# A change to a kernel

A Trainium2 kernel in Tile. Each change is traced through the code before it is run; then its result is given, and at the end why.

## The inputs

From the reference program:

~~~python
D_MODEL = 1024
BATCH = 1
SEQ = 256
DEPTH = 2
D_CONV = D_MODEL
CONV_GROUPS = 8
SHORT_CONV_K = 3
D_RNN = D_MODEL
RNN_HEADS = 4
RNN_HEAD_DIM = D_RNN // RNN_HEADS
RNN_CONV_K = 4
LRU_C = 8.0
N_BRANCH = 2
D_FF = 2816
D_IN = 3 * D_CONV + 2 * D_RNN + N_BRANCH * D_MODEL
SPLITS = (D_CONV, 2 * D_CONV, 3 * D_CONV, 3 * D_CONV + D_RNN, 3 * D_CONV + 2 * D_RNN)
ALPHA = (2.0 * DEPTH) ** 0.25
BETA = (8.0 * DEPTH) ** -0.25
LN_EPS = 1e-5
kernel_name = "hybrid_shortconv_rglru_macaron_deepnorm"
_drawn_inputs = setup_inputs
def setup_inputs(seed: int = 0) -> dict:
    key = jax.random.key(seed)
    ks = jax.random.split(key, 20)
    f32 = jnp.float32
    nrm = lambda k, shape, scale: jax.random.normal(k, shape, f32) * scale
    x = jax.random.normal(ks[0], (BATCH, SEQ, D_MODEL), f32)
    w_in = nrm(ks[1], (DEPTH, D_MODEL, D_IN), D_MODEL ** -0.5)
    b_merge = nrm(ks[2], (DEPTH, N_BRANCH * D_MODEL), 0.1)
    sc_w = nrm(ks[3], (DEPTH, SHORT_CONV_K, D_CONV), SHORT_CONV_K ** -0.5)
    rc_w = nrm(ks[4], (DEPTH, RNN_CONV_K, D_RNN), RNN_CONV_K ** -0.5)
    rc_b = nrm(ks[5], (DEPTH, D_RNN), 0.02)
    rg_w = nrm(ks[6], (DEPTH, 2, RNN_HEADS, RNN_HEAD_DIM, RNN_HEAD_DIM), RNN_HEAD_DIM ** -0.5)
    rg_b = nrm(ks[7], (DEPTH, 2, D_RNN), 0.1)
    u = jax.random.uniform(ks[8], (DEPTH, D_RNN), f32, 0.9, 0.999)
    s_a = u ** (1.0 / LRU_C)
    a_param = jnp.log(s_a) - jnp.log1p(-s_a)
    w_out_conv = nrm(ks[9], (DEPTH, D_CONV, D_MODEL), D_CONV ** -0.5)
    w_out_rnn = nrm(ks[10], (DEPTH, D_RNN, D_MODEL), D_RNN ** -0.5)
    w_o = nrm(ks[11], (DEPTH, D_MODEL, D_MODEL), BETA * D_MODEL ** -0.5)
    ffn_w1 = nrm(ks[12], (DEPTH, 2, D_MODEL, 2 * D_FF), D_MODEL ** -0.5)
    ffn_w2 = nrm(ks[13], (DEPTH, 2, D_FF, D_MODEL), BETA * D_FF ** -0.5)
    ln_g = 1.0 + nrm(ks[14], (DEPTH, 3, D_MODEL), 0.02)
    ln_b = nrm(ks[15], (DEPTH, 3, D_MODEL), 0.02)
    return {"x": x, "w_in": w_in, "b_merge": b_merge, "sc_w": sc_w, "rc_w": rc_w,
            "rc_b": rc_b, "rg_w": rg_w, "rg_b": rg_b, "a_param": a_param,
            "w_out_conv": w_out_conv, "w_out_rnn": w_out_rnn, "w_o": w_o,
            "ffn_w1": ffn_w1, "ffn_w2": ffn_w2, "ln_g": ln_g, "ln_b": ln_b}
def setup_inputs(seed=0):
    import zlib
    import numpy as np
    out = dict(_drawn_inputs(seed))
    spreads = {}
    factors = {'b_merge': 5.035, 'rc_b': 3.927, 'rg_b': 8.0}
    for name, (base, spread) in spreads.items():
        noise = np.random.default_rng([zlib.crc32(name.encode()), seed]).standard_normal(out[name].shape)
        drawn = base * np.exp(spread * noise) if base else spread * noise
        out[name] = __import__('jax').numpy.asarray(drawn.astype(out[name].dtype))
    for name, factor in factors.items():
        out[name] = (out[name] * factor).astype(out[name].dtype)
    return out
~~~

## The kernel

This version passes the check below.

~~~python
import math
from contextlib import ExitStack, nullcontext
import concourse.bass as bass
import concourse.tile as tile
from concourse import mybir
from concourse.masks import make_identity
from concourse._compat import with_exitstack
F32 = mybir.dt.float32
F32R = mybir.dt.float32r
AF = mybir.ActivationFunctionType
ALU = mybir.AluOpType
P = 128
NBUF = 6
NRAW = 4
NSLOT = 14
LAG = 3
LOOK = 6
WARM = 8
NFILL = 2
AHEAD = 400
MIX = [
    (t.rstrip("0123"), int(t[-1]) if t[-1].isdigit() else 0)
    for t in (
        "c0 x0 v0 x1 x2 x3 rg0 c1 rg1 b0 v1 rg2 b1 rg3 sqrt c2 v2 b2 c3 v3 b3 lru0 gb0 lru1 "
        "wc0 wc1 wc2 lru2 wc3 ga0 ga1 lru3 ga2 ga3 y0 y1 y2 y3 gb1 gb2 gb3 wr0 wr1 wr2 wr3"
    ).split()
]
class Unit:
    def __init__(self, srcs, shape):
        self.srcs, self.shape = srcs, shape
@with_exitstack
def trunk_kernel(
    ctx: ExitStack,
    tc: tile.TileContext,
    x: bass.AP,
    w_in: bass.AP,
    b_merge: bass.AP,
    sc_w: bass.AP,
    rc_w: bass.AP,
    rc_b: bass.AP,
    rg_w: bass.AP,
    rg_b: bass.AP,
    a_param: bass.AP,
    w_out_conv: bass.AP,
    w_out_rnn: bass.AP,
    w_o: bass.AP,
    ffn_w1: bass.AP,
    ffn_w2: bass.AP,
    ln_g: bass.AP,
    ln_b: bass.AP,
    out: bass.AP,
):
    nc = tc.nc
    _, S, D = x.shape
    DEPTH = w_in.shape[0]
    DFF = ffn_w2.shape[2]
    NT = S // P
    KD = D // P
    KF = DFF // P
    NPF = KF // 2
    ALPHA = (2.0 * DEPTH) ** 0.25
    EPS = 1e-5
    GC = math.sqrt(2.0 / math.pi)
    NPAIR = KD // 2
    const = ctx.enter_context(tc.tile_pool(name="const", bufs=1))
    praw = ctx.enter_context(tc.tile_pool(name="praw", bufs=NRAW))
    phi = ctx.enter_context(tc.tile_pool(name="phi", bufs=NBUF))
    plo = ctx.enter_context(tc.tile_pool(name="plo", bufs=NBUF))
    act = ctx.enter_context(tc.tile_pool(name="act", bufs=NSLOT))
    small = ctx.enter_context(tc.tile_pool(name="small", bufs=4))
    pw = ctx.enter_context(tc.tile_pool(name="pw", bufs=8, space=bass.MemoryType.PSUM))
    def slot(name, dt=F32):
        return act.tile([P, 2, S], dt, tag="s", name=name)
    def bank(name):
        return pw.tile([P, 512], F32, tag="w", name=name)
    def f(ap):
        return ap.bitcast(F32)
    ident = const.tile([P, P], F32, name="ident")
    xtok = const.tile([P, NT, D], F32, name="xtok")
    xh = const.tile([P, KD, S], F32R, name="xh")
    xl = const.tile([P, KD, S], F32R, name="xl")
    yh = const.tile([P, KD * S + 128], F32R, name="yh")
    yl = const.tile([P, KD * S + 128], F32R, name="yl")
    gB = const.tile([P, D], F32, name="gB")
    bB = const.tile([P, D], F32, name="bB")
    NV = 13 * KD
    O_BM, O_SC, O_RC, O_RB, O_RG, O_A = 0, 2 * KD, 5 * KD, 9 * KD, 10 * KD, 12 * KD
    vec = const.tile([P, DEPTH, NV], F32, name="vec")
    hbm = const.tile([P, DEPTH, 2 * KD], F32, name="hbm")
    hrg = const.tile([P, DEPTH, 2 * KD], F32, name="hrg")
    sp2 = const.tile([P, DEPTH, KD], F32, name="sp2")
    tiny = const.tile([P, 1], F32, name="tiny")
    mhalf = const.tile([P, 1], F32, name="mhalf")
    def load_x(hh):
        for t in range(NT):
            cols = slice(hh * 512, (hh + 1) * 512)
            nc.sync.dma_start(out=xtok[:, t, cols], in_=x[0, t * P : (t + 1) * P, cols])
    rows = []
    def load_vectors():
        r = slot("rows")[:NV, :, :P]
        for src, o, n in (
            (b_merge, O_BM, 2 * KD),
            (sc_w.rearrange("l k d -> l (k d)"), O_SC, 3 * KD),
            (rc_w.rearrange("l k d -> l (k d)"), O_RC, 4 * KD),
            (rc_b, O_RB, KD),
            (rg_b.rearrange("l k d -> l (k d)"), O_RG, 2 * KD),
            (a_param, O_A, KD),
        ):
            nc.sync.dma_start(out=r[o : o + n], in_=src.rearrange("l (r p) -> r l p", p=P))
        rows.extend(r[:, l, :] for l in range(DEPTH))
    def vectors_pe():
        ps = bank("vps")
        for l in range(DEPTH):
            nc.tensor.transpose(ps[:, l * NV : (l + 1) * NV], rows[l], ident[:NV, :NV])
        nc.scalar.copy(vec.rearrange("p l v -> p (l v)"), ps[:, : DEPTH * NV])
    def vectors_post():
        nc.vector.tensor_scalar_mul(hbm, vec[:, :, O_BM : O_BM + 2 * KD], 0.5)
        nc.vector.tensor_scalar_mul(hrg, vec[:, :, O_RG : O_RG + 2 * KD], 0.5)
        a = vec[:, :, O_A : O_A + KD]
        shp = [P, DEPTH, KD]
        t = {n: const.tile(shp, F32, name=f"sp_{n}") for n in ("na", "e", "base", "d", "q", "acc")}
        nc.vector.scalar_tensor_tensor(t["na"], a, -1.0, a, op0=ALU.mult, op1=ALU.min)
        nc.gpsimd.memset(t["base"], math.e)
        nc.gpsimd.tensor_tensor(t["e"], t["base"], t["na"], op=ALU.pow)
        nc.vector.tensor_scalar_add(t["d"], t["e"], 2.0)
        nc.vector.reciprocal(t["d"], t["d"])
        nc.vector.tensor_mul(t["d"], t["d"], t["e"])
        nc.vector.tensor_mul(t["q"], t["d"], t["d"])
        nc.vector.tensor_scalar_mul(t["acc"], t["q"], 1.0 / 19)
        for n in (17, 15, 13, 11, 9, 7, 5, 3):
            nc.vector.scalar_tensor_tensor(
                t["acc"], t["acc"], 1.0 / n, t["q"], op0=ALU.add, op1=ALU.mult
            )
        nc.vector.scalar_tensor_tensor(t["acc"], t["acc"], 1.0, t["d"], op0=ALU.add, op1=ALU.mult)
        nc.vector.tensor_scalar(t["na"], a, -1.0, 0.0, op0=ALU.mult, op1=ALU.max)
        nc.vector.scalar_tensor_tensor(
            t["na"], t["acc"], 2.0, t["na"], op0=ALU.mult, op1=ALU.add
        )
        nc.vector.tensor_scalar_mul(sp2, t["na"], 2.0)
    units = []
    last_mm = [None]
    gate = [None, 0]
    def unit(srcs, shape):
        units.append(Unit(srcs, shape))
        return units[-1]
    def unit_a(w, c0):
        return unit([(0, w[:, c0 : c0 + 256].rearrange("(k p) c -> p k c", p=P))], (KD, 256))
    def unit_b(w, q):
        return unit([(0, w[q * 256 : (q + 1) * 256, :].rearrange("(k p) c -> p k c", p=P))], (2, D))
    def unit_half(parts, h):
        n = 512 // len(parts)
        srcs = []
        for i, (w, c0) in enumerate(parts):
            s = w[h * 512 : (h + 1) * 512, c0 : c0 + n].rearrange("(k p) c -> p k c", p=P)
            srcs.append((i * n, s))
        return unit(srcs, (4, 512))
    def load_unit(u, parts=1):
        u.raw = praw.tile([P, 2048], F32, tag="raw", name="raw")
        u.hi = phi.tile([P, 2048], F32R, tag="hi", name="hi")
        u.lo = plo.tile([P, 2048], F32R, tag="lo", name="lo")
        view = lambda t: t.rearrange("p (a b) -> p a b", b=u.shape[-1])
        u.h, u.l = view(u.hi), view(u.lo)
        n = u.shape[0] // parts
        for i in range(parts):
            ks = slice(i * n, (i + 1) * n)
            for c0, src in u.srcs:
                u.load = nc.sync.dma_start(out=view(u.raw)[:, ks, c0 : c0 + src.shape[-1]], in_=src[:, ks])
    def high(u, i=0, parts=1, copy=None):
        part = slice(i * 2048 // parts, (i + 1) * 2048 // parts)
        (copy or nc.scalar.copy)(u.hi[:, part], u.raw[:, part])
    def low(u, i=0, parts=1):
        part = slice(i * 2048 // parts, (i + 1) * 2048 // parts)
        with tc.issue_after(gate[0]) if gate[1] else nullcontext():
            nc.vector.tensor_sub(u.lo[:, part], u.raw[:, part], f(u.hi[:, part]))
        gate[1] = max(gate[1] - 1, 0)
    def emit_unit(u):
        load_unit(u)
        high(u)
        low(u)
    def mm(ps, lhs, rhs, first, last):
        last_mm[0] = nc.tensor.matmul(ps, lhs, rhs, start=first, stop=last).ins
        return last_mm[0]
    def mm_cols(ps, u, c, xs, first=True, last=True):
        for k, ah, al in xs:
            mm(ps, u.h[:, k, c : c + P], ah, first and k == xs[0][0], False)
        for k, ah, al in xs:
            mm(ps, u.h[:, k, c : c + P], al, False, False)
        for k, ah, al in xs:
            mm(ps, u.l[:, k, c : c + P], ah, False, last and k == xs[-1][0])
    def row(t, k, n, shift=0):
        return t[:, shift + k * S : shift + (k + n) * S]
    def split(name, v, j=NPAIR, shift=0):
        if j < NPAIR:
            h, lo = (row(t, 2 * j, 2, shift).rearrange("p (a b) -> p a b", b=S) for t in (yh, yl))
        else:
            h, lo = slot(name + "h", F32R), slot(name + "l", F32R)
        nc.scalar.copy(h, v)
        nc.vector.tensor_sub(lo, v, f(h))
        return h, lo
    steps = []
    def step(pe=None, post=None, free=0, need=()):
        steps.append((pe, post, free, need))
    def x_pairs():
        return [(k, xh[:, k, :], xl[:, k, :]) for k in range(KD)]
    def warm_up(n):
        ps = bank("warm")
        for i in range(n):
            nc.tensor.matmul(ps, warm[:, :P], warm, start=True, stop=True)
    def turn(t, hh):
        ps = bank("xT")
        for i in range(4):
            c = 4 * hh + i
            nc.tensor.transpose(ps[:, i * P : (i + 1) * P], xtok[:, t, c * P : (c + 1) * P], ident)
        v = ps.rearrange("p (k s) -> p k s", s=P)
        dh = xh[:, 4 * hh : 4 * hh + 4, t * P : (t + 1) * P]
        dl = xl[:, 4 * hh : 4 * hh + 4, t * P : (t + 1) * P]
        nc.scalar.copy(dh, v)
        return dl, v, dh
    def rest(dl, v, dh):
        return nc.vector.tensor_sub(dl, v, f(dh))
    def transpose_x(t, hh):
        return rest(*turn(t, hh))
    def load_gb(l, n, behind):
        with tc.issue_after(behind.load.ins):
            nc.sync.dma_start(out=gB, in_=ln_g[l, n : n + 1, :].broadcast_to([P, D]))
            nc.sync.dma_start(out=bB, in_=ln_b[l, n : n + 1, :].broadcast_to([P, D]))
    def layer_norm(t, acc, c, last):
        st = small.tile([P, len(acc), 6], F32, tag="st", name="st")
        mv = small.tile([P, 2], F32, tag="mv", name="mv")
        rs = small.tile([P, 1], F32, tag="rs", name="rs")
        z = xtok[:, t, :]
        for i, (c0, n, ps) in enumerate(acc):
            zc = z[:, c0 : c0 + n]
            nc.vector.scalar_tensor_tensor(zc, ps, c, zc, op0=ALU.mult, op1=ALU.add)
            nc.vector.bn_stats(st[:, i, :], zc)
        nc.vector.bn_aggr(mv, st)
        nc.vector.tensor_scalar_add(rs, mv[:, 1:2], EPS)
        nc.gpsimd.tensor_tensor(rs, rs, mhalf, op=ALU.pow)
        for hh in range(2):
            s_ = slice(hh * 512, (hh + 1) * 512)
            nc.vector.scalar_tensor_tensor(z[:, s_], z[:, s_], mv[:, 0:1], gB[:, s_], op0=ALU.subtract, op1=ALU.mult)
            nc.vector.scalar_tensor_tensor(z[:, s_], z[:, s_], rs, bB[:, s_], op0=ALU.mult, op1=ALU.add)
            if last:
                nc.sync.dma_start(out=out[0, t * P : (t + 1) * P, s_], in_=z[:, s_])
            elif t == 0:
                transpose_x(t, hh)
    def form_b(us, stat, c, l, n, last):
        Q = len(us)
        cuts = [[(0, 512), (512, 512)] for _ in range(NT)]
        if last:
            cuts[NT - 1] = [(0, 512), (512, 256), (768, 256)]
        acc = {}
        def pe(q, t, i):
            c0, n_ = cuts[t][i]
            if q == 0:
                acc[t, i] = bank("acc")[:, :n_]
            for kk in range(2):
                sh, sl = stat(q, kk, t)
                wh, wl = us[q].h[:, kk, c0 : c0 + n_], us[q].l[:, kk, c0 : c0 + n_]
                mm(acc[t, i], sh, wh, q == 0 and kk == 0, False)
                mm(acc[t, i], sl, wh, False, False)
                mm(acc[t, i], sh, wl, False, q == Q - 1 and kk == 1)
        for q in range(Q - LAG):
            step(lambda q=q: [pe(q, t, i) for t in range(NT) for i in range(len(cuts[t]))],
                 (lambda: load_gb(l, n, us[0])) if q == 0 else None, 1, [us[q]])
        for t in range(NT):
            for i in range(len(cuts[t])):
                for q in range(Q - LAG, Q):
                    free = int(last and t == NT - 1 and i == len(cuts[t]) - 1)
                    step(lambda q=q, t=t, i=i: pe(q, t, i), None, free, [us[q]])
            def norm(t=t):
                with tc.high_priority(offset=AHEAD):
                    layer_norm(t, [(*cuts[t][i], acc[t, i]) for i in range(len(cuts[t]))], c, last)
            step(None, norm)
    def filler(us, post, tokens_first):
        ps, behind = {}, [None]
        nb = len(us) // 2
        def pe(t, b, h, lo_=0, hi_=3):
            if h == 0 and lo_ == 0:
                ps[t, b] = bank("fill")
            u, p_, o = us[2 * b + h], ps[t, b], t * P
            ks = [4 * h + kk for kk in range(4)]
            for n, (x_, w_) in list(enumerate(((xh, u.h), (xl, u.h), (xh, u.l))))[lo_:hi_]:
                for kk, k in enumerate(ks):
                    ins = mm(p_, x_[:, k, o : o + P], w_[:, kk, :], n == 0 and k == 0, n == 2 and k == KD - 1)
            behind[0] = ins
        def turn_second():
            with tc.high_priority(offset=AHEAD), tc.issue_after(behind[0]):
                transpose_x(1, 0)
                gate[:] = [transpose_x(1, 1).ins, LAG]
        def opening():
            for t in range(NT):
                ps[t, 0] = bank("fill")
            def go(h, i, act, w, last=False):
                for t in range(NT):
                    for kk in (2 * i, 2 * i + 1):
                        k = 4 * h + kk
                        first = act is xh and w is us[0].h and k == 0
                        mm(ps[t, 0], act[:, k, t * P : (t + 1) * P], w[:, kk, :], first, last and k == KD - 1)
            with tc.manual_schedule(engines={nc.tensor.engine, nc.scalar.engine, nc.vector.engine}):
                warm_up(WARM)
                xs = [turn(t, 0) for t in range(NT)]
                warm_up(WARM // 2 - 1)
                rest(*xs[0])
                for h in range(2):
                    u = us[h]
                    for i in range(2):
                        high(u, i, 2, nc.vector.tensor_copy if h + i == 0 else None)
                        go(h, i, xh, u.h)
                        if h + i == 0:
                            rest(*xs[1])
                        if (h, i) == (0, 1):
                            xs = [turn(t, 1) for t in range(NT)]
                        if h == 1 and i == 0:
                            for x_ in xs:
                                rest(*x_)
                        low(u, i, 2)
                        go(h, i, xl, u.h)
                        go(h, i, xh, u.l, last=True)
        order = [(t, b, h) for t in range(NT) for b in range(nb) for h in range(2)]
        if not tokens_first:
            step(opening, lambda: [post(t, 0, ps[t, 0]) for t in range(NT)], 2, us[:2])
            order = [(t, b, h) for b in range(1, nb) for h in range(2) for t in range(NT)]
        for i, (t, b, h) in enumerate(order):
            if tokens_first and i == len(order) // 2 - 1:
                step(lambda t=t, b=b, h=h: pe(t, b, h, 0, 2))
                step(turn_second, None, LAG)
                step(lambda t=t, b=b, h=h: pe(t, b, h, 2, 3), lambda t=t, b=b: post(t, b, ps[t, b]), 0, [us[2 * b + h]])
                continue
            step(lambda t=t, b=b, h=h: pe(t, b, h), (lambda t=t, b=b: post(t, b, ps[t, b])) if h == 1 else None,
                 int(t == 1), [us[2 * b + h]])
        step(None, lambda: nc.scalar.mul(xtok, xtok, ALPHA))
    def ffn(l, i, n, last):
        w1, w2 = ffn_w1[l, i], ffn_w2[l, i]
        hs = {}
        opens = (l, i) == (0, 0)
        nfill = NFILL if opens else 1
        fill = [unit_half([(w1, 256 * b), (w1, DFF + 256 * b)], h) for b in range(nfill) for h in range(2)]
        ga, up = {}, {}
        for j in range(nfill, NPF):
            ga[j] = unit_a(w1, 256 * j)
            up[j] = unit_a(w1, DFF + 256 * j)
        us = [unit_b(w2, q) for q in range(NPF)]
        def swish(g, u, shape, name):
            v = slot(name)
            o = v.rearrange("p a b -> p (a b)")[:, : shape]
            nc.scalar.activation(o, g, AF.Tanh, scale=0.5)
            nc.vector.scalar_tensor_tensor(o, o, 1.0, g, op0=ALU.add, op1=ALU.mult)
            nc.vector.tensor_mul(o, o, u)
            return v
        tok = {}
        def post_fill(t, b, ps):
            tok[t, b] = swish(ps[:, 0:256], ps[:, 256:512], 256, "hf")
        filler(fill, post_fill, not opens)
        def fill_transposes(b):
            ps = bank("hT")
            h, lo = slot("h0h", F32R), slot("h0l", F32R)
            for t in range(NT):
                v = tok[t, b].rearrange("p a b -> p (a b)")
                for c in range(2):
                    with tc.issue_after(last_mm[0]):
                        nc.tensor.transpose(
                            ps[:, c * S + t * P : c * S + (t + 1) * P], v[:, c * P : (c + 1) * P], ident
                        )
            p3 = ps.rearrange("p (c s) -> p c s", s=S)
            nc.scalar.copy(h, p3)
            nc.vector.tensor_sub(lo, p3, f(h))
            hs[b] = h, lo
        banks = {}
        def pe(j, which, u):
            b = bank("gu")
            banks[j, which] = b
            for c in range(2):
                mm_cols(b[:, c * S : (c + 1) * S], u, c * P, x_pairs())
        def post(j):
            v = swish(banks[j, 0], banks[j, 1], 512, "hv")
            hs[j] = split("h", v, j - 5 if 5 <= j < 9 else NPAIR, 16)
        for j in range(nfill, NPF):
            step(lambda j=j: pe(j, 0, ga[j]), None, 1, [ga[j]])
            if 1 <= j - nfill <= nfill:
                step(lambda b=j - nfill - 1: fill_transposes(b))
            step(lambda j=j: pe(j, 1, up[j]), lambda j=j: post(j), 1, [up[j]])
        form_b(us, lambda q, kk, t: [v[:, kk, t * P : (t + 1) * P] for v in hs[q]], 0.25, l, n, last)
    def mixer(l, n):
        w = w_in[l]
        fill = [unit_half([(w, 3 * D)], h) for h in range(2)]
        cols = {"c": (w, D), "v": (w, 2 * D), "b": (w, 0), "x": (w, 3 * D), "y": (w, 4 * D), "ga": (w, 5 * D), "gb": (w, 6 * D),
                "wc": (w_out_conv[l], 0), "wr": (w_out_rnn[l], 0)}
        U = {}
        for key, j in MIX:
            if key in cols and (key, j) not in (("x", 0), ("x", 1)):
                U[key, j] = unit_a(cols[key][0], cols[key][1] + 256 * j)
            elif (key, j) == ("rg", 0):
                for g in range(2):
                    U["rg", g] = unit(
                        [(0, rg_w[l, g].rearrange("h (i p) j -> p (h i) j", p=P))], (2 * NPAIR, 256)
                    )
        us = [unit_b(w_o[l], q) for q in range(NPAIR)]
        V = lambda o, c: vec[:, l, o + c : o + c + 1]
        T = {}
        B = {}
        def post_fill(t, b, ps):
            T["xt", t, b] = slot("xt").rearrange("p a b -> p (a b)")
            nc.scalar.copy(T["xt", t, b], ps)
        filler(fill, post_fill, True)
        def x_transposes(j):
            B["x", j] = bank("x")
            for c in range(2):
                for t in range(NT):
                    o = (j % 2) * 256 + c * P
                    with tc.issue_after(last_mm[0]):
                        nc.tensor.transpose(
                            B["x", j][:, c * S + t * P : c * S + (t + 1) * P], T["xt", t, j // 2][:, o : o + P], ident
                        )
        def proj(key, j):
            b = bank(key)
            B[key, j] = b
            for c in range(2):
                mm_cols(b[:, c * S : (c + 1) * S], U[key, j], c * P, x_pairs())
        def ch(b, c):
            return b[:, c * S : (c + 1) * S]
        def post_x(j):
            ps, xc = B["x", j], slot("xc")
            for c in range(2):
                g = 2 * j + c
                nc.scalar.activation(
                    xc[:, c, :], ch(ps, c), AF.Identity, scale=V(O_RC + 3 * KD, g), bias=V(O_RB, g)
                )
                for d in (1, 2, 3):
                    nc.vector.scalar_tensor_tensor(
                        xc[:, c, d:], ch(ps, c)[:, : S - d], V(O_RC + (3 - d) * KD, g), xc[:, c, d:],
                        op0=ALU.mult, op1=ALU.add,
                    )
            T["xc", j] = xc
            with tc.high_priority(offset=AHEAD):
                T["xs", j] = split("xc", xc, j)
        def post_c(j):
            T["cs", j] = slot("cs")
            nc.scalar.copy(T["cs", j].rearrange("p a b -> p (a b)"), B["c", j])
        def post_v(j):
            cv, o = T["cs", j], slot("cvc")
            flat = cv.rearrange("p a b -> p (a b)")
            nc.vector.tensor_mul(flat, flat, B["v", j])
            for c in range(2):
                g = 2 * j + c
                nc.scalar.activation(o[:, c, :], cv[:, c, :], AF.Copy, scale=V(O_SC + 2 * KD, g))
                for d in (1, 2):
                    nc.vector.scalar_tensor_tensor(
                        o[:, c, d:], cv[:, c, : S - d], V(O_SC + (2 - d) * KD, g), o[:, c, d:],
                        op0=ALU.mult, op1=ALU.add,
                    )
            T["cvc", j] = o
        def post_b(j):
            o = T["cvc", j].rearrange("p a b -> p (a b)")
            nc.vector.tensor_mul(o, o, B["b", j])
            T["yc", j] = split("yc", T["cvc", j], j)
        def rg(g, hd):
            b = bank("rg")
            B["rg", g] = b
            h, lo = T["xs", hd]
            for c in range(2):
                mm_cols(ch(b, c), U["rg", g], c * P, [(2 * hd + i, h[:, i, :], lo[:, i, :]) for i in range(2)])
        def post_rg(hd):
            ti, s = slot("ti"), slot("s")
            for c in range(2):
                ck = 2 * hd + c
                nc.scalar.activation(
                    ti[:, c, :], ch(B["rg", 0], c), AF.Tanh, scale=0.5, bias=hrg[:, l, ck : ck + 1]
                )
            for c in range(2):
                ck = 2 * hd + c
                nc.scalar.activation(
                    s[:, c, :], ch(B["rg", 1], c), AF.Tanh, scale=0.5, bias=hrg[:, l, KD + ck : KD + ck + 1]
                )
            for c in range(2):
                ck = 2 * hd + c
                sp = sp2[:, l, ck : ck + 1]
                nc.scalar.activation(s[:, c, :], s[:, c, :], AF.Tanh, scale=sp, bias=sp)
            xc = T["xc", hd]
            nc.vector.scalar_tensor_tensor(xc, ti, 1.0, xc, op0=ALU.add, op1=ALU.mult)
            T["s", hd] = s
        def sqrt_all():
            for hd in range(NPAIR):
                T["y", hd] = slot("y")
                nc.scalar.activation(T["y", hd], T["s", hd], AF.Sqrt, bias=tiny)
        def lru(hd):
            s, y, e = T["s", hd], T["y", hd], T["xc", hd]
            d, q, a = slot("d"), slot("q"), slot("a")
            nc.scalar.activation(q, y, AF.Square)
            nc.vector.scalar_tensor_tensor(d, s, 1.0, y, op0=ALU.add, op1=ALU.mult)
            nc.vector.reciprocal(d, d)
            nc.vector.tensor_add(q, q, s)
            nc.vector.tensor_mul(q, q, d)
            nc.scalar.activation(a, q, AF.Square)
            nc.vector.scalar_tensor_tensor(a, s, 1.0, a, op0=ALU.add, op1=ALU.mult)
            nc.scalar.activation(a, a, AF.Copy, scale=-0.5, bias=1.0)
            nc.vector.tensor_mul(q, q, e)
            nc.vector.tensor_copy(q[:, :, 0:1], e[:, :, 0:1])
            for c in range(2):
                nc.vector.tensor_tensor_scan(d[:, c, :], a[:, c, :], q[:, c, :], 0.0, op0=ALU.mult, op1=ALU.add)
            T["h", hd] = d
        def post_y(j):
            ps, v = B["y", j], slot("gv")
            o = v.rearrange("p a b -> p (a b)")
            nc.scalar.activation(o, ps, AF.Square)
            nc.scalar.activation(o, o, AF.Copy, scale=0.044715, bias=1.0)
            nc.vector.tensor_mul(o, o, ps)
            nc.scalar.activation(o, o, AF.Tanh, scale=GC)
            nc.vector.scalar_tensor_tensor(o, o, 1.0, ps, op0=ALU.add, op1=ALU.mult)
            nc.vector.tensor_mul(v, v, T["h", j])
            T["yr", j] = split("yr", v, j)
        def gate(key, j, o):
            t = slot(key)
            for c in range(2):
                ck = o + 2 * j + c
                nc.scalar.activation(
                    t[:, c, :], ch(B[key, j], c), AF.Tanh, scale=0.5, bias=hbm[:, l, ck : ck + 1]
                )
            T[key, j] = t
        def out_proj(key, src, j):
            b = bank(key)
            B[key, j] = b
            xs = [(k, row(yh, k, 1), row(yl, k, 1)) for k in range(KD)]
            for c in range(2):
                for part in (xs,) if src == "yc" else (xs[: KD - 2], xs[KD - 2 :]):
                    mm_cols(ch(b, c), U[key, j], c * P, part, part[0][0] == 0, part[-1][0] == KD - 1)
        def post_wc(j):
            T["ya", j] = slot("ya")
            nc.scalar.copy(T["ya", j].rearrange("p a b -> p (a b)"), B["wc", j])
        def post_ga(j):
            gate("ga", j, 0)
            y = T["ya", j]
            nc.vector.scalar_tensor_tensor(y, T["ga", j], 1.0, y, op0=ALU.add, op1=ALU.mult)
        def post_gb(j):
            gate("gb", j, KD)
        def post_wr(j):
            m = T["gb", j]
            t = m.rearrange("p a b -> p (a b)")
            nc.vector.scalar_tensor_tensor(t, t, 1.0, B["wr", j], op0=ALU.add, op1=ALU.mult)
            nc.vector.scalar_tensor_tensor(m, m, 0.25, T["ya", j], op0=ALU.mult, op1=ALU.add)
            T["m", j] = split("m", m)
        post = {"x": post_x, "c": post_c, "v": post_v, "b": post_b, "rg": post_rg, "y": post_y, "wc": post_wc,
                "ga": post_ga, "gb": post_gb, "wr": post_wr}
        for key, j in MIX:
            after = lambda key=key, j=j: post[key](j)
            if key == "sqrt":
                step(None, sqrt_all)
            elif key == "lru":
                step(None, lambda j=j: lru(j))
            elif key == "x" and j < 2:
                step(lambda j=j: x_transposes(j), after)
            elif key == "rg":
                step(lambda j=j: (rg(0, j), rg(1, j)), after, 2 * int(j == NPAIR - 1), [U["rg", 0], U["rg", 1]])
            elif key in ("wc", "wr"):
                src = {"wc": "yc", "wr": "yr"}[key]
                step(lambda key=key, j=j, src=src: out_proj(key, src, j), after, 1, [U[key, j]])
            else:
                step(lambda key=key, j=j: proj(key, j), after, 1, [U[key, j]])
        form_b(us, lambda q, kk, t: [v[:, kk, t * P : (t + 1) * P] for v in T["m", q]], 0.5, l, n, False)
    for l in range(DEPTH):
        ffn(l, 0, 0, False)
        mixer(l, 1)
        ffn(l, 1, 2, l == DEPTH - 1)
    nc.scalar.preload_act_table(AF.Tanh)
    make_identity(nc, ident)
    warm = act.tile([P, 2 * S], F32R, tag="s", name="warm")
    nc.vector.memset(f(warm), 1.0)
    nc.vector.memset(tiny, 1e-30)
    nc.vector.memset(mhalf, -0.5)
    for hh in range(2):
        load_x(hh)
        load_unit(units[hh], 2)
    done, freed = 2, 0
    for i, (pe, post, free, need) in enumerate(steps):
        while i and done < min(len(units), freed + LOOK):
            emit_unit(units[done])
            done += 1
            if done == 4:
                load_vectors()
        if pe:
            pe()
        if post:
            post()
        freed += free
        if i == 2:
            vectors_pe()
            vectors_post()
_INS = ["x", "w_in", "b_merge", "sc_w", "rc_w", "rc_b", "rg_w", "rg_b", "a_param",
        "w_out_conv", "w_out_rnn", "w_o", "ffn_w1", "ffn_w2", "ln_g", "ln_b"]
_OUTS = [((1, 256, 1024), "float32")]
def kernel(**inputs):
    import numpy as _np
    import concourse.bacc as _bacc
    import concourse.tile as _tile
    from concourse import mybir as _mybir
    from concourse.bass_utils import run_bass_kernel_spmd as _run
    nc = _bacc.Bacc("TRN2", target_bir_lowering=False, num_devices=1)
    arrays, args = {}, []
    for name in _INS:
        a = _np.ascontiguousarray(inputs[name])
        arrays[f"in_{name}_dram"] = a
        args.append(nc.dram_tensor(f"in_{name}_dram", a.shape, _mybir.dt.from_np(a.dtype), kind="ExternalInput").ap())
    for i, (shape, dtype) in enumerate(_OUTS):
        dt = _mybir.dt.from_np(_np.dtype(dtype))
        args.append(nc.dram_tensor(f"out_{i}_dram", shape, dt, kind="ExternalOutput").ap())
    with _tile.TileContext(nc) as tc:
        trunk_kernel(tc, *args)
    r = _run(nc, [arrays], core_ids=[0])
    got = tuple(r.results[0][f"out_{i}_dram"] for i in range(len(_OUTS)))
    return got[0]
~~~

## The check

Each version is built for the chip and then run in the instruction-level simulator with its race detector on. The run must end, and the outputs must be finite and agree with the reference within bounds. A version can fail by a data race, a semaphore race, a deadlock, NaN or inf, wrong values, a read of memory that it has not written, or a refusal by the build. The simulator fills memory that was never written with NaN and refuses most reads of bytes that still belong to an earlier tile. Tile gives a tile its slot at its first write; tiles of one tag take their slots in the order in which the code first writes them, while other ready work may be reordered; a deadlock over slots is found when the kernel is built.

## Change 1, to the kernel above

~~~diff
--- before.py
+++ after.py
@@ -11,8 +11,10 @@
 ALU = mybir.AluOpType
 P = 128
 NBUF = 6
-NRAW = 4
-NSLOT = 14
+NRAW = 3
+NSLOT = 15
+PAD = 128
+OFF = 112
 LAG = 3
 LOOK = 6
 WARM = 8
@@ -21,13 +23,13 @@
 MIX = [
     (t.rstrip("0123"), int(t[-1]) if t[-1].isdigit() else 0)
     for t in (
-        "c0 x0 v0 x1 x2 x3 rg0 c1 rg1 b0 v1 rg2 b1 rg3 sqrt c2 v2 b2 c3 v3 b3 lru0 gb0 lru1 "
-        "wc0 wc1 wc2 lru2 wc3 ga0 ga1 lru3 ga2 ga3 y0 y1 y2 y3 gb1 gb2 gb3 wr0 wr1 wr2 wr3"
+        "c0 x0 x1 v0 x2 x3 rg0 c1 rg1 b0 v1 rg2 b1 rg3 sqrt c2 v2 b2 c3 v3 b3 lru0 lru1 "
+        "wc0 wc1 wc2 lru2 wc3 ga0 ga1 lru3 ga2 ga3 y0 y1 y2 y3 gb2 gb3 gb0 gb1 wr0 wr1 wr2 wr3"
     ).split()
 ]
 class Unit:
     def __init__(self, srcs, shape):
-        self.srcs, self.shape = srcs, shape
+        self.srcs, self.shape, self.off = srcs, shape, 0
 @with_exitstack
 def trunk_kernel(
     ctx: ExitStack,
@@ -153,11 +155,13 @@
         for i, (w, c0) in enumerate(parts):
             s = w[h * 512 : (h + 1) * 512, c0 : c0 + n].rearrange("(k p) c -> p k c", p=P)
             srcs.append((i * n, s))
-        return unit(srcs, (4, 512))
+        u = unit(srcs, (4, 512))
+        u.off = OFF
+        return u
     def load_unit(u, parts=1):
         u.raw = praw.tile([P, 2048], F32, tag="raw", name="raw")
-        u.hi = phi.tile([P, 2048], F32R, tag="hi", name="hi")
-        u.lo = plo.tile([P, 2048], F32R, tag="lo", name="lo")
+        u.hi = phi.tile([P, 2048 + PAD], F32R, tag="hi", name="hi")[:, u.off : u.off + 2048]
+        u.lo = plo.tile([P, 2048 + PAD], F32R, tag="lo", name="lo")[:, u.off : u.off + 2048]
         view = lambda t: t.rearrange("p (a b) -> p a b", b=u.shape[-1])
         u.h, u.l = view(u.hi), view(u.lo)
         n = u.shape[0] // parts
@@ -244,7 +248,7 @@
                 nc.sync.dma_start(out=out[0, t * P : (t + 1) * P, s_], in_=z[:, s_])
             elif t == 0:
                 transpose_x(t, hh)
-    def form_b(us, stat, c, l, n, last):
+    def form_b(us, stat, c, l, n, last, between=None):
         Q = len(us)
         cuts = [[(0, 512), (512, 512)] for _ in range(NT)]
         if last:
@@ -263,6 +267,8 @@
         for q in range(Q - LAG):
             step(lambda q=q: [pe(q, t, i) for t in range(NT) for i in range(len(cuts[t]))],
                  (lambda: load_gb(l, n, us[0])) if q == 0 else None, 1, [us[q]])
+            if q == 1 and between:
+                step(between)
         for t in range(NT):
             for i in range(len(cuts[t])):
                 for q in range(Q - LAG, Q):
@@ -340,7 +346,8 @@
         for j in range(nfill, NPF):
             ga[j] = unit_a(w1, 256 * j)
             up[j] = unit_a(w1, DFF + 256 * j)
-        us = [unit_b(w2, q) for q in range(NPF)]
+        qs = list(range(nfill, NPF - LAG)) + list(range(nfill)) + list(range(NPF - LAG, NPF))
+        us = [unit_b(w2, q) for q in qs]
         def swish(g, u, shape, name):
             v = slot(name)
             o = v.rearrange("p a b -> p (a b)")[:, : shape]
@@ -377,18 +384,19 @@
             hs[j] = split("h", v, j - 5 if 5 <= j < 9 else NPAIR, 16)
         for j in range(nfill, NPF):
             step(lambda j=j: pe(j, 0, ga[j]), None, 1, [ga[j]])
-            if 1 <= j - nfill <= nfill:
-                step(lambda b=j - nfill - 1: fill_transposes(b))
             step(lambda j=j: pe(j, 1, up[j]), lambda j=j: post(j), 1, [up[j]])
-        form_b(us, lambda q, kk, t: [v[:, kk, t * P : (t + 1) * P] for v in hs[q]], 0.25, l, n, last)
+        def first_blocks():
+            for b in range(nfill):
+                fill_transposes(b)
+        form_b(us, lambda q, kk, t: [v[:, kk, t * P : (t + 1) * P] for v in hs[qs[q]]], 0.25, l, n, last, first_blocks)
     def mixer(l, n):
         w = w_in[l]
-        fill = [unit_half([(w, 3 * D)], h) for h in range(2)]
+        fill = [unit_half([(w, 6 * D)], h) for h in range(2)]
         cols = {"c": (w, D), "v": (w, 2 * D), "b": (w, 0), "x": (w, 3 * D), "y": (w, 4 * D), "ga": (w, 5 * D), "gb": (w, 6 * D),
                 "wc": (w_out_conv[l], 0), "wr": (w_out_rnn[l], 0)}
         U = {}
         for key, j in MIX:
-            if key in cols and (key, j) not in (("x", 0), ("x", 1)):
+            if key in cols and (key, j) not in (("gb", 0), ("gb", 1)):
                 U[key, j] = unit_a(cols[key][0], cols[key][1] + 256 * j)
             elif (key, j) == ("rg", 0):
                 for g in range(2):
@@ -400,17 +408,17 @@
         T = {}
         B = {}
         def post_fill(t, b, ps):
-            T["xt", t, b] = slot("xt").rearrange("p a b -> p (a b)")
-            nc.scalar.copy(T["xt", t, b], ps)
+            T["gt", t] = slot("gt").rearrange("p a b -> p (a b)")
+            nc.scalar.copy(T["gt", t], ps)
         filler(fill, post_fill, True)
-        def x_transposes(j):
-            B["x", j] = bank("x")
+        def gb_transposes(j):
+            B["gb", j] = bank("gb")
             for c in range(2):
                 for t in range(NT):
                     o = (j % 2) * 256 + c * P
                     with tc.issue_after(last_mm[0]):
                         nc.tensor.transpose(
-                            B["x", j][:, c * S + t * P : c * S + (t + 1) * P], T["xt", t, j // 2][:, o : o + P], ident
+                            B["gb", j][:, c * S + t * P : c * S + (t + 1) * P], T["gt", t][:, o : o + P], ident
                         )
         def proj(key, j):
             b = bank(key)
@@ -484,21 +492,21 @@
                 T["y", hd] = slot("y")
                 nc.scalar.activation(T["y", hd], T["s", hd], AF.Sqrt, bias=tiny)
         def lru(hd):
-            s, y, e = T["s", hd], T["y", hd], T["xc", hd]
-            d, q, a = slot("d"), slot("q"), slot("a")
-            nc.scalar.activation(q, y, AF.Square)
-            nc.vector.scalar_tensor_tensor(d, s, 1.0, y, op0=ALU.add, op1=ALU.mult)
+            s, q, e = T["s", hd], T["y", hd], T["xc", hd]
+            d = slot("d")
+            nc.vector.scalar_tensor_tensor(d, s, 1.0, q, op0=ALU.add, op1=ALU.mult)
+            nc.scalar.activation(q, q, AF.Square)
             nc.vector.reciprocal(d, d)
             nc.vector.tensor_add(q, q, s)
             nc.vector.tensor_mul(q, q, d)
-            nc.scalar.activation(a, q, AF.Square)
-            nc.vector.scalar_tensor_tensor(a, s, 1.0, a, op0=ALU.add, op1=ALU.mult)
-            nc.scalar.activation(a, a, AF.Copy, scale=-0.5, bias=1.0)
+            nc.scalar.activation(d, q, AF.Square)
+            nc.vector.scalar_tensor_tensor(d, s, 1.0, d, op0=ALU.add, op1=ALU.mult)
+            nc.scalar.activation(d, d, AF.Copy, scale=-0.5, bias=1.0)
             nc.vector.tensor_mul(q, q, e)
             nc.vector.tensor_copy(q[:, :, 0:1], e[:, :, 0:1])
             for c in range(2):
-                nc.vector.tensor_tensor_scan(d[:, c, :], a[:, c, :], q[:, c, :], 0.0, op0=ALU.mult, op1=ALU.add)
-            T["h", hd] = d
+                nc.vector.tensor_tensor_scan(s[:, c, :], d[:, c, :], q[:, c, :], 0.0, op0=ALU.mult, op1=ALU.add)
+            T["h", hd] = s
         def post_y(j):
             ps, v = B["y", j], slot("gv")
             o = v.rearrange("p a b -> p (a b)")
@@ -547,8 +555,8 @@
                 step(None, sqrt_all)
             elif key == "lru":
                 step(None, lambda j=j: lru(j))
-            elif key == "x" and j < 2:
-                step(lambda j=j: x_transposes(j), after)
+            elif key == "gb" and j < 2:
+                step(lambda j=j: gb_transposes(j), after)
             elif key == "rg":
                 step(lambda j=j: (rg(0, j), rg(1, j)), after, 2 * int(j == NPAIR - 1), [U["rg", 0], U["rg", 1]])
             elif key in ("wc", "wr"):
@@ -576,7 +584,8 @@
             emit_unit(units[done])
             done += 1
             if done == 4:
-                load_vectors()
+                with tc.high_priority(offset=AHEAD), tc.issue_after(units[3].load.ins):
+                    load_vectors()
         if pe:
             pe()
         if post:
~~~

### Trace

1. The hunks in order.
- Constants: `NRAW` 4 to 3 (tag "raw"), `NSLOT` 14 to 15 (tag "s"), new `PAD = 128`, `OFF = 112`.
- `MIX`: x1 before v0; gb0 leaves its place after lru0; the tail becomes gb2 gb3 gb0 gb1.
- `Unit.off`; half units get `off = OFF`; "hi" and "lo" tiles become 2176 wide, sliced to 2048.
- `form_b`: optional step `between`, emitted after q == 1.
- `ffn`: w2 units ordered by `qs`; `fill_transposes` moves into `first_blocks`; `hs[qs[q]]`.
- `mixer`: the filler computes gb columns (6*D) instead of x; `T["gt", t]`; `gb_transposes`; x0, x1 become ordinary units.
- `lru`: one new slot `d`; y is overwritten as q, and s receives the scan.
- `load_vectors` gets priority and an `issue_after`.

2. SBUF bytes per partition. Before: raw 4×8192 = 32768, hi+lo 12×8192 = 98304, act 14×2048 = 28672, sum 159744. After: 3×8192 = 24576, 12×8704 = 104448, 15×2048 = 30720, sum 159744. The total is unchanged. The slice 112..2160 lies inside 2176, and byte offset 448 is 4-aligned, which meets the element alignment that the Trainium skill (SBUF — State Buffer) requires. Every write and read goes through the same slice, so the pad is never read.

3. `qs`. KF = 22, NPF = 11. With nfill = 2: [2..7, 0, 1, 8, 9, 10]. With nfill = 1: [1..7, 0, 8, 9, 10]. `us[q]` is built from w2 block `qs[q]` and `stat` reads `hs[qs[q]]`, so the pairs match. hs[0] is first read at q = 6 or 7, after `first_blocks` has run behind q = 1. `start` still falls on q == 0 and `stop` on q == 10.

4. Mixer with a single K-step before the tail: Q = 4, `range(Q - LAG)` is q = 0 only, and `between` is None. Nothing changes there.

5. PSUM banks in the ffn. Do the acc banks block "hT"? Four acc banks are live, five in the last ffn (`cuts[NT - 1]` has three pieces). The "gu" banks are released by `post(10)`, which needs act slots only. One or two "hT" banks make at most 6 of 8, and each is freed by its `nc.scalar.copy(h, p3)` and `tensor_sub`.

6. Act slots in the opening ffn (nfill = 2), where `tok` now lives longer. Held until `first_blocks`: tok, 4 slots. "warm" is released after `opening`; "rows" after `vectors_pe` at i == 2. `split` uses yh/yl for j = 5..8 and two slots for j = 2, 3, 4, 9, 10. After post(9): 4 + 8 = 12. post(10): hv makes 13, h and l make 15. That equals `NSLOT`, and hv is released after the split, leaving 14.

7. Continuing: form_b q = 0 reads hs[2] for all t, i and frees 2; q = 1 frees hs[3]. The count is 10. `fill_transposes(0)` takes 2 (12) and frees tok[0,0], tok[1,0] (10); b = 1 takes 2 and frees 2. Every request is met by a release emitted earlier. For nfill = 1: tok 2, hs 1–4 8, hs 9 2 gives 12; post(10) peaks at 15; q = 0, 1 free 4. The leftover T["m"] slots of the mixer are released by its form_b, which precedes. The peak fits exactly.

8. Act slots in the mixer, gt held almost throughout (2). c0: cs 3. x0: xc 4 (split into yh/yl rows, j < 4). x1: 5. v0: cvc, cs freed, 5. x2, x3: 7. rg0: ti, s, ti freed, 8. c1 9. rg1 10. b0 frees cvc0, 9. v1 9. rg2 10. b1 9. rg3 peak 11, then 10 (gt 2, xc 4, s 4). sqrt: 14. c2: 15. v2: `slot("cvc")` is a 16th.

9. Is that count right? At v2 the live tiles are gt 2, xc0–3 (read in `lru` as e), s0–3 (read in `lru`), y0–3 (read in `lru`), cs2: 15. `post_v` writes `o` with `nc.scalar.activation(o[:, c, :], cv[:, c, :], AF.Copy, ...)`, reading cv = cs2, so cs2 cannot be released first. Check against the passing code: xt freed at x1, so xc 4, s 4, y 4, cs2, cvc2 = 14 = old `NSLOT`. The method reproduces the constant. The new code adds gt 2 and only one slot.

10. Can reordering free a slot? Same-tag tiles are first written in code order: y0..y3, cs2, cvc2, cs3, cvc3, then d of lru0. Candidates for release:
- gt: read by `gb_transposes`, both j = 0 and j = 1 read `T["gt", t]` for both t. They carry `tc.issue_after(last_mm[0])`, the last matmul of gb3 or earlier. Their banks have tag "w" and are first written after the banks of wc0–3, y0–3, gb2–3. wc0 needs yc2, which needs cvc2. Blocked.
- y, s, xc of head 0: `lru(0)` opens with `scalar_tensor_tensor(d, s, 1.0, q, ...)`, the first write of `d`, ordered behind cvc2. `activation(q, q, AF.Square)` must follow that read of q. Everything else depends on d. Blocked.
- cs2: its last readers write `o`. Blocked.
- Earlier tiles (cvc1, ti, hs of the previous ffn) are already counted as released.
No release precedes the first write of cvc2, so it waits for a slot that only work behind it can free. This is a cycle on every schedule, in layer 0.

11. Remaining places. `lru` arithmetic: d = (s+1)·y, q = y², d = 1/d, q = (q+s)·d, d = q², d = (s+1)·d, d = 1 − d/2, q·e, scan into s. The values equal the old ones, and s is not read after the scan starts. `gb_transposes` j = 0 reads columns 0..255 and j = 1 columns 256..511 of 6*D, matching `cols["gb"]` offsets and `gate` with KD + 2j + c.

12. Unit accounting in the mixer: x0, x1 gain a unit and a free each through `proj`; gb0, gb1 lose both. Units are created in `MIX` order, so the balance holds. `units[3].load` exists when done == 4, since `emit_unit(units[3])` has just run. With three raw slots, a raw tile is freed by its `high` and `low`; units 0 and 1 hold two until `opening`, emitted before unit 2.

13. Weighing. Space, alignment, indices and arithmetic close. The ffn fits at exactly 15. The mixer needs 16 "s" slots at v2 with 15 available, and step 10 finds no escape. A deadlock over slots is found at build, ahead of any simulated fault. The forecast is a deadlock on the first write of cvc2.

Verdict before the run: it deadlocks (chance of passing: 5 in 100).

### Result

The version deadlocked.

~~~text
DeadlockException: Deadlock detected!
Tile cvc_2792 (needed by I-2794, InstActivation from kernel.py::454) is waiting for a slot of tag 's' of pool 'act' (bufs=15); all of that tag's slots are held by cs_2735, gt_1864, gt_1897, s_2317, s_2409, s_2565, s_2658, xc_2012, xc_2078, xc_2207, xc_2273, y_2678, y_2680, y_2682, y_2684.
Tile hi_3120 (needed by I-3123, InstTensorCopy from kernel.py::174) is waiting for a slot of tag 'hi' (without tag= or offset=, a tile's tag is its name) of pool 'phi' (bufs=6); all of that tag's slots are held by hi_2738, hi_2801, hi_2859, hi_2916, hi_2979, hi_3037.
Tile ga_3309 (needed by I-3310, InstMatmult from kernel.py::185) is waiting for a slot of tag 'w' of pool 'pw' (bufs=8); all of that tag's slots are held by b_2806, b_2984, c_2864, v_2921, wc_3068, wc_3125, wc_3182, wc_3252.
Tile raw_3303 (needed by I-3306, InstDMACopy from kernel.py::171) is waiting for a slot of tag 'raw' (without tag= or offset=, a tile's tag is its name) of pool 'praw' (bufs=3); all of that tag's slots are held by raw_3119, raw_3176, raw_3233.
If the tiles on a line above must be live at the same time, raise bufs= for their tag or give some of them another tag.
  line 615, in kernel: with _tile.TileContext(nc) as tc:
~~~

## Trying a fix

Steps 8 to 10 found this: the message's `cvc_2792` is their sixteenth slot, and its 15 holders match the list of step 9. The lines for `hi`, `w` and `raw` follow from it. Running `lru0` before `c2` returns three slots in time.

~~~diff
--- before.py
+++ after.py
@@ -24,5 +24,5 @@
     (t.rstrip("0123"), int(t[-1]) if t[-1].isdigit() else 0)
     for t in (
-        "c0 x0 x1 v0 x2 x3 rg0 c1 rg1 b0 v1 rg2 b1 rg3 sqrt c2 v2 b2 c3 v3 b3 lru0 lru1 "
+        "c0 x0 x1 v0 x2 x3 rg0 c1 rg1 b0 v1 rg2 b1 rg3 sqrt lru0 c2 v2 b2 c3 v3 b3 lru1 "
         "wc0 wc1 wc2 lru2 wc3 ga0 ga1 lru3 ga2 ga3 y0 y1 y2 y3 gb2 gb3 gb0 gb1 wr0 wr1 wr2 wr3"
     ).split()
~~~

After `sqrt` 14 slots are held; `d` of `lru(0)` is the fifteenth, and its end frees `d`, `y0` and `xc0`, leaving 12. Then `cs2` and `cvc2` reach 14, and so do `cs3` and `cvc3`; `lru2` also peaks at 14. Units and space are unchanged. The risk is a second fault in the tail or in later ffns, where `post(10)` fills all 15 slots; the recount finds none. Chance of passing: 87 in 100.

The patched version passed the check.

The run confirms that slots of tag "s" now suffice in both layers; the patched version was not run on a chip. The patch cures the fault and keeps the change's hunks apart from the place of `lru0`. It gives up freedom in ordering: `cs` and `cvc` of pairs 2 and 3 are first written after `d` of `lru(0)`. A sixteenth slot would also supply `cvc2`, but its 2048 bytes per partition do not fit as the code stands: the raw, hi, lo and act pools take 159744 bytes and the tiles of `const` about 52200, while the Trainium skill (SBUF — State Buffer) gives about 208 KiB, 212992 bytes, as usable. Something else would have to shrink first.

## Why change 1 failed

The rule is Tile's slot rule, given under the check: a tile gets its slot at its first write, and tiles of one tag are first written in code order, so work that needs the waiting tile, or a later tile of its tag, cannot supply its slot. In the original kernel the filler's "xt" tiles had been released by x1, which kept the same point within `NSLOT`; the "gt" tiles live on until near the end of `MIX`.

On a chip. The build stops while the instructions are being ordered, so no program exists and nothing reaches a chip.

The trace in hindsight. Step 8 decided it, and steps 9 and 10 hold as well: the check against the old `NSLOT` and the search for an escape. In step 11, "s is not read after the scan starts" holds for the old values of s; `post_y` reads the scan result there as `T["h", j]`. The patched version keeps the ffn code and passes, which shows that the ffn fits in `NSLOT`, as steps 6 and 7 counted.

To carry over. When a change lengthens the life of tiles of a shared tag, recount the live tiles at every step up to their new last read, including the output slot of a step that still reads its input, and compare the peak with `bufs`. Where the peak is higher, look for a holder whose last use can run before the waiting write, as step 10 does; the build deadlocks only if there is none.
